# TensorE start-up of the SSD layer: semaphore gating of the dt projection and the first projection unit on the split weights

A Trainium2 kernel in raw Bass, reviewed for correctness before it was run.

## The reference

~~~python
import math
import jax, jax.numpy as jnp
from jax import lax
import numpy as np
D_MODEL = 1024
BATCH = 1
SEQ = 512
DEPTH = 2
N_MIXERS = 2
N_SSD_LAYERS = (DEPTH + 1) // 2
N_ATTN_LAYERS = DEPTH // 2
SSD_EXPAND = 2
SSD_D_INNER = SSD_EXPAND * D_MODEL
SSD_HEADDIM = 64
SSD_HEADS = SSD_D_INNER // SSD_HEADDIM
SSD_D_STATE = 128
SSD_GROUPS = 8
SSD_HPG = SSD_HEADS // SSD_GROUPS
SSD_CONV = 5
SSD_CHUNK = 128
SSD_GN = SSD_GROUPS * SSD_D_STATE
SSD_CONV_DIM = SSD_D_INNER + 2 * SSD_GN
SSD_IN_DIM = SSD_D_INNER + SSD_CONV_DIM + 2 * SSD_HEADS
ATTN_HEADS = 8
ATTN_HEAD_DIM = 64
ATTN_V_HEAD = 2 * ATTN_HEAD_DIM
ATTN_QK_DIM = ATTN_HEADS * 2 * ATTN_HEAD_DIM
ATTN_V_DIM = ATTN_HEADS * ATTN_V_HEAD
ATTN_IN_DIM = 2 * ATTN_QK_DIM + 2 * ATTN_V_DIM
Q_BLOCK = 128
REL_BUCKETS = 32
REL_MAX_DIST = 128
RMS_EPS = 1e-6
kernel_name = "bidir_hybrid_ssd_diffattn_trunk"
def rmsnorm(x, w):
    x32 = x.astype(jnp.float32)
    y = x32 * lax.rsqrt(jnp.mean(x32 * x32, axis=-1, keepdims=True) + RMS_EPS)
    return (y * w.astype(jnp.float32)).astype(x.dtype)
def t5_bucket(rel):
    nb = REL_BUCKETS // 2
    max_exact = nb // 2
    ret = (rel > 0).astype(jnp.int32) * nb
    n = jnp.abs(rel)
    nf = jnp.maximum(n, 1).astype(jnp.float32)
    large = max_exact + (jnp.log(nf / max_exact) / math.log(REL_MAX_DIST / max_exact)
                         * (nb - max_exact)).astype(jnp.int32)
    large = jnp.minimum(large, nb - 1)
    return ret + jnp.where(n < max_exact, n, large)
def ssd_chunked(xin, a, bm, cm):
    b, l, g, r, p = xin.shape
    c = l // SSD_CHUNK
    q = SSD_CHUNK
    X = xin.reshape(b, c, q, g, r, p)
    B = bm.reshape(b, c, q, g, SSD_D_STATE)
    C = cm.reshape(b, c, q, g, SSD_D_STATE)
    A = jnp.transpose(a.reshape(b, c, q, g, r), (0, 3, 4, 1, 2))
    a_cs = jnp.cumsum(A, axis=-1)
    seg = a_cs[..., :, None] - a_cs[..., None, :]
    mask = jnp.tril(jnp.ones((q, q), dtype=bool))
    L = jnp.where(mask, jnp.exp(jnp.minimum(seg, 0.0)), 0.0)
    y_diag = jnp.einsum('bclgn,bcsgn,bgrcls,bcsgrp->bclgrp', C, B, L, X)
    decay_states = jnp.exp(a_cs[..., -1:] - a_cs)
    states = jnp.einsum('bcsgn,bgrcs,bcsgrp->bcgrpn', B, decay_states, X)
    chunk_decay = jnp.exp(a_cs[..., -1])
    def step(carry, inp):
        s_c, d_c = inp
        new = carry * d_c[..., None, None] + s_c
        return new, carry
    init = jnp.zeros_like(states[:, 0])
    _, prev = lax.scan(step, init, (jnp.moveaxis(states, 1, 0), jnp.moveaxis(chunk_decay, -1, 0)))
    prev = jnp.moveaxis(prev, 0, 1)
    y_off = jnp.einsum('bclgn,bcgrpn,bgrcl->bclgrp', C, prev, jnp.exp(a_cs))
    return (y_diag + y_off).reshape(b, l, g, r, p).astype(xin.dtype)
def ssd_mixer(h, w_in, conv_w, conv_b, dt_bias, a_log, d_skip, norm_w, w_out):
    b, l, _ = h.shape
    proj = h @ w_in
    z, xbc, dt = jnp.split(proj, [SSD_D_INNER, SSD_D_INNER + SSD_CONV_DIM], axis=-1)
    half = SSD_CONV // 2
    xbc = lax.conv_general_dilated(xbc, conv_w[:, None, :], (1,), [(half, half)],
                                   dimension_numbers=('NWC', 'WIO', 'NWC'),
                                   feature_group_count=SSD_CONV_DIM)
    xbc = jax.nn.silu(xbc + conv_b)
    xs, bm, cm = jnp.split(xbc, [SSD_D_INNER, SSD_D_INNER + SSD_GN], axis=-1)
    xs = xs.reshape(b, l, SSD_GROUPS, SSD_HPG, SSD_HEADDIM)
    bm = bm.reshape(b, l, SSD_GROUPS, SSD_D_STATE)
    cm = cm.reshape(b, l, SSD_GROUPS, SSD_D_STATE)
    dt = jax.nn.softplus((dt.reshape(b, l, 2, SSD_HEADS) + dt_bias).astype(jnp.float32))
    a = -jnp.exp(a_log.astype(jnp.float32))
    def direction(d_idx, flip):
        dtg = dt[:, :, d_idx].reshape(b, l, SSD_GROUPS, SSD_HPG)
        xin = xs * dtg[..., None].astype(xs.dtype)
        aa = dtg * a[d_idx].reshape(SSD_GROUPS, SSD_HPG)
        B_, C_ = bm, cm
        if flip:
            xin, aa, B_, C_ = (jnp.flip(t, axis=1) for t in (xin, aa, B_, C_))
        y = ssd_chunked(xin, aa, B_, C_)
        return jnp.flip(y, axis=1) if flip else y
    y = direction(0, False) + direction(1, True) \
        + xs * d_skip.reshape(SSD_GROUPS, SSD_HPG)[:, :, None]
    y = y.reshape(b, l, SSD_D_INNER)
    y = rmsnorm(y * jax.nn.silu(z), norm_w)
    return y @ w_out
def diff_attn_mixer(h, w_in, q_norm, k_norm, lam_vec, subln, w_out, rel_bias, layer_idx):
    b, l, _ = h.shape
    proj = h @ w_in
    q, k, v, z = jnp.split(proj, [ATTN_QK_DIM, 2 * ATTN_QK_DIM, 2 * ATTN_QK_DIM + ATTN_V_DIM], axis=-1)
    q = rmsnorm(q.reshape(b, l, ATTN_HEADS, 2, ATTN_HEAD_DIM), q_norm) * (ATTN_HEAD_DIM ** -0.5)
    k = rmsnorm(k.reshape(b, l, ATTN_HEADS, 2, ATTN_HEAD_DIM), k_norm)
    v = v.reshape(b, l, ATTN_HEADS, ATTN_V_HEAD)
    lam_init = 0.8 - 0.6 * math.exp(-0.3 * layer_idx)
    lv = lam_vec.astype(jnp.float32)
    lam = jnp.exp(jnp.sum(lv[0] * lv[1])) - jnp.exp(jnp.sum(lv[2] * lv[3])) + lam_init
    nb = l // Q_BLOCK
    qblocks = jnp.moveaxis(q.reshape(b, nb, Q_BLOCK, ATTN_HEADS, 2, ATTN_HEAD_DIM), 1, 0)
    kpos = jnp.arange(l, dtype=jnp.int32)
    def block(args):
        qb, i = args
        qpos = i * Q_BLOCK + jnp.arange(Q_BLOCK, dtype=jnp.int32)
        bias = rel_bias[t5_bucket(kpos[None, :] - qpos[:, None])]
        bias = jnp.transpose(bias, (2, 0, 1)).astype(jnp.float32)
        s = jnp.einsum('bqhtd,bkhtd->bhtqk', qb, k).astype(jnp.float32) + bias[None, :, None]
        pr = jax.nn.softmax(s, axis=-1)
        attn = pr[:, :, 0] - lam * pr[:, :, 1]
        return jnp.einsum('bhqk,bkhe->bqhe', attn.astype(v.dtype), v)
    o = lax.map(block, (qblocks, jnp.arange(nb, dtype=jnp.int32)))
    o = jnp.moveaxis(o, 0, 1).reshape(b, l, ATTN_HEADS, ATTN_V_HEAD)
    o = rmsnorm(o, subln) * (1.0 - lam_init)
    o = o.reshape(b, l, ATTN_V_DIM) * jax.nn.silu(z)
    return o @ w_out
def setup_inputs(seed: int = 0) -> dict:
    key = jax.random.key(seed)
    ks = jax.random.split(key, 20)
    f32 = jnp.float32
    nrm = lambda k, shape, scale: jax.random.normal(k, shape, f32) * scale
    NS, NA = N_SSD_LAYERS, N_ATTN_LAYERS
    x = jax.random.normal(ks[0], (BATCH, SEQ, D_MODEL), f32)
    norm_w = 1.0 + nrm(ks[1], (DEPTH, D_MODEL), 0.1)
    ssd_w_in = nrm(ks[2], (NS, D_MODEL, SSD_IN_DIM), D_MODEL ** -0.5)
    ssd_conv_w = nrm(ks[3], (NS, SSD_CONV, SSD_CONV_DIM), SSD_CONV ** -0.5)
    ssd_conv_b = nrm(ks[4], (NS, SSD_CONV_DIM), 0.02)
    dt0 = jnp.exp(jax.random.uniform(ks[5], (NS, 2, SSD_HEADS), f32)
                  * (math.log(0.1) - math.log(0.001)) + math.log(0.001))
    ssd_dt_bias = dt0 + jnp.log(-jnp.expm1(-dt0))
    ssd_a_log = jnp.log(jax.random.uniform(ks[6], (NS, 2, SSD_HEADS), f32, 1.0, 16.0))
    ssd_d = 1.0 + nrm(ks[7], (NS, SSD_HEADS), 0.1)
    ssd_norm_w = 1.0 + nrm(ks[8], (NS, SSD_D_INNER), 0.1)
    ssd_w_out = nrm(ks[9], (NS, SSD_D_INNER, D_MODEL), SSD_D_INNER ** -0.5)
    attn_w_in = nrm(ks[10], (NA, D_MODEL, ATTN_IN_DIM), D_MODEL ** -0.5)
    attn_q_norm = 1.0 + nrm(ks[11], (NA, ATTN_HEAD_DIM), 0.1)
    attn_k_norm = 1.0 + nrm(ks[12], (NA, ATTN_HEAD_DIM), 0.1)
    attn_lambda = nrm(ks[13], (NA, 4, ATTN_HEAD_DIM), 0.1)
    attn_subln = 1.0 + nrm(ks[14], (NA, ATTN_V_HEAD), 0.1)
    attn_w_out = nrm(ks[15], (NA, ATTN_V_DIM, D_MODEL), ATTN_V_DIM ** -0.5)
    rel_bias = nrm(ks[16], (REL_BUCKETS, ATTN_HEADS), 0.5)
    return {"x": x, "norm_w": norm_w,
            "ssd_w_in": ssd_w_in, "ssd_conv_w": ssd_conv_w, "ssd_conv_b": ssd_conv_b,
            "ssd_dt_bias": ssd_dt_bias, "ssd_a_log": ssd_a_log, "ssd_d": ssd_d,
            "ssd_norm_w": ssd_norm_w, "ssd_w_out": ssd_w_out,
            "attn_w_in": attn_w_in, "attn_q_norm": attn_q_norm, "attn_k_norm": attn_k_norm,
            "attn_lambda": attn_lambda, "attn_subln": attn_subln, "attn_w_out": attn_w_out,
            "rel_bias": rel_bias}
def reference(x, norm_w, ssd_w_in, ssd_conv_w, ssd_conv_b, ssd_dt_bias, ssd_a_log, ssd_d,
              ssd_norm_w, ssd_w_out, attn_w_in, attn_q_norm, attn_k_norm, attn_lambda,
              attn_subln, attn_w_out, rel_bias):
    h = x
    for i in range(DEPTH):
        hn = rmsnorm(h, norm_w[i])
        j = i // N_MIXERS
        if i % N_MIXERS == 0:
            out = ssd_mixer(hn, ssd_w_in[j], ssd_conv_w[j], ssd_conv_b[j], ssd_dt_bias[j],
                            ssd_a_log[j], ssd_d[j], ssd_norm_w[j], ssd_w_out[j])
        else:
            out = diff_attn_mixer(hn, attn_w_in[j], attn_q_norm[j], attn_k_norm[j],
                                  attn_lambda[j], attn_subln[j], attn_w_out[j], rel_bias, i)
        h = h + out.astype(h.dtype)
    return h
_drawn_inputs = setup_inputs
def setup_inputs(seed=0):
    import zlib
    import numpy as np
    out = dict(_drawn_inputs(seed))
    spreads = {}
    factors = {'attn_q_norm': 3.129, 'attn_k_norm': 3.475, 'attn_lambda': 8.0}
    for name, (base, spread) in spreads.items():
        noise = np.random.default_rng([zlib.crc32(name.encode()), seed]).standard_normal(out[name].shape)
        drawn = base * np.exp(spread * noise) if base else spread * noise
        out[name] = __import__('jax').numpy.asarray(drawn.astype(out[name].dtype))
    for name, factor in factors.items():
        out[name] = (out[name] * factor).astype(out[name].dtype)
    return out
~~~

## The kernel before

This version passed the check below.

Parts that the change does not touch are left out, as marked.

~~~python
import math
from contextlib import ExitStack
from typing import NamedTuple
import numpy as np
import concourse.bass as bass
from concourse import mybir
F32 = mybir.dt.float32
F32R = mybir.dt.float32r
ALU = mybir.AluOpType
ACT = mybir.ActivationFunctionType
AXX = mybir.AxisListType.X
ds = bass.ds
P = 128
L = 512
NC = L // P
D = 1024
KT = D // P
EPS = 1e-6
RING = 4
AHEAD = 3
HEADS, HD, N = 32, 64, 128
GROUPS = 8
HPG = HEADS // GROUPS
GW = HPG * HD
DI = HEADS * HD
COL_X, COL_B, COL_C, COL_DT = DI, 2 * DI, 2 * DI + GROUPS * N, 2 * DI + 2 * GROUPS * N
TAPS = 5
CT = (DI + 2 * GROUPS * N) // P
GT = DI // P
SLOTS = 6
UNITS_SSD = GROUPS * SLOTS
UNITS_O1 = 2 * (DI // (2 * P))
AH = 8
SEG = 128
UPH = KT // 2
U_O1 = UNITS_SSD
U_AT = U_O1 + UNITS_O1
U_O2 = U_AT + AH * UPH
U_END = U_O2 + 2 * (AH // 2)
O2_UNITS = ((0, 0), (0, 1), (0, 2), (1, 0), (1, 1), (1, 2), (0, 3), (1, 3))
O2_SPLITS = {(AH, 0): 3, (AH, 2): 4, (AH, 4): 5, (AH + 1, 0): 6, (AH + 1, 2): 7}
LAM_INIT = 0.8 - 0.6 * math.exp(-0.3 * 1)
BUCKETS, MAX_DIST = 32, 128
BW = 2 * L - P
# ... lines 45 to 47 left out
PC_END = PC_D + GT
# ... lines 49 to 79 left out
def build(nc, x, norm_w, ssd_w_in, ssd_conv_w, ssd_conv_b, ssd_dt_bias, ssd_a_log, ssd_d,
# ... lines 81 to 83 left out
    with stack:
        def sb(name, shape, dt=F32, where=stack):
            return where.enter_context(nc.sbuf_tensor(name, shape, dt))
        def sem(name):
            return stack.enter_context(nc.semaphore(name))
# ... lines 89 to 107 left out
        BT = sb("BT", [P, L], F32, ssd)
# ... lines 109 to 154 left out
        bank = [stack.enter_context(nc.psum_tensor(f"bank{i}", [P, L], F32)) for i in range(8)]
        acs_rows = nc.dram_tensor("acs_rows", (2 * HEADS, L), F32).ap()
        exp_rows = nc.dram_tensor("exp_rows", (2, HEADS, L), F32).ap()
        bias_rows = nc.dram_tensor("bias_rows", (AH, 2 * L), F32).ap()
# ... lines 159 to 171 left out
        raw_in = [sem(f"raw_in{i}") for i in range(RING)]
        hi_done, lo_done, unit_done = sem("hi_done"), sem("lo_done"), sem("unit_done")
        evac, conv_done, tan_done, silu_done = sem("evac"), sem("conv_done"), sem("tan_done"), sem("silu_done")
        tr_done, x_nat_in, rows_in, mask_done, exp_done, m_done = (
# ... lines 176 to 277 left out
        def _(sp):
            def free_raw(u):
                after(sp, lo_done, u.plus(1 - RING).u)
            def ssd_loads(m, half, slots=range(SLOTS)):
                it = m * 2 + 1 + half
# ... lines 283 to 356 left out
        def _(pool):
# ... lines 358 to 384 left out
            def split_lo(u):
                s = u.slot
                pool.wait_ge(hi_done, u.u + 1)
                nc.gpsimd.tensor_tensor(w_lo[:, s, :], w_raw[:, s, :], f32(w_hi[:, s, :]), ALU.subtract)\
                    .then_inc(lo_done, 1)
            pool.wait_ge(dtw_hi, 1)
            pool.wait_ge(hn_nat, NC)
# ... lines 392 to 501 left out
        def _(act):
            own = Own(act, own_a)
            def split_hi(u):
# ... lines 505 to 507 left out
                if isinstance(u.m, int) and u.u == 3:
                    act.wait_ge(dt_mm, 1)
                nc.scalar.copy(w_hi[:, s, :], w_raw[:, s, :]).then_inc(hi_done, 1)
            for dst, src in par_rows[:3]:
                act.dma_start(dst, src).then_inc(par_in, 16)
# ... lines 513 to 797 left out
        def _(dve):
            own = Own(dve, own_v)
            V = nc.vector
# ... lines 801 to 1003 left out
            OWN_V = 2 * (4 * (TAPS - 2) + 3 + 6)
            with dve.Fori(1, 3) as m:
                own.enter(m - 1, OWN_V)
                ssd_iteration(m, 0)
                ssd_iteration(m, 1)
            own.leave(2)
            ssd_iteration(3, 0)
            ssd_iteration(3, 1, range(2))
            for t in range(2 * SLOTS - 2, GT):
                gated_lo(t)
            dve.wait_ge(bias_out, 16)
            dve.wait_ge(ssq_mm, 1)
            V.tensor_scalar(small[:, 12:16], bank[4][:, 0:NC], 0.25 / DI, EPS, ALU.mult, ALU.add)\
                .then_inc(ssq_sb, 1)
            def next_lo(k):
                dve.wait_ge(hT_hi, k + 1)
                V.scalar_tensor_tensor(hn_lo[:, k, :], bank[k][:, :], par[:, PC_N1 + k:PC_N1 + k + 1],
                                       f32(hn_hi[:, k, :]), ALU.mult, ALU.subtract).then_inc(hT_lo, 1)
            dve.wait_ge(rstdy, 1)
            dve.wait_ge(xres_in, 16 * NC)
            for hf in range(2):
                dve.wait_ge(unit_done, U_O1 + (hf + 1) * UNITS_O1 // 2)
                for c in range(NC):
                    part = h[:, c, hf * 512:hf * 512 + 512]
                    V.scalar_tensor_tensor(part, bank[4 * hf + c][:, :], small[:, 16 + c:17 + c], part,
                                           ALU.mult, ALU.add).then_inc(h_half, 1)
                if hf == 0:
                    for k in range(NC):
                        next_lo(k)
            dve.wait_ge(h_ss, 2 * NC)
            own(V.tensor_tensor(small[:, 28:32], small[:, 20:24], small[:, 24:28], ALU.add))
            V.tensor_scalar(small[:, 32:36], small[:, 28:32], 1.0 / D, EPS, ALU.mult, ALU.add).then_inc(h_ms, 1)
            for k in range(NC, KT):
                next_lo(k)
            dve.wait_ge(att_in, 96)
            V.scalar_tensor_tensor(chan[:, 3:4], chan[:, 0:1], float(HD) ** -0.5, chan[:, 1:2],
                                   ALU.mult, ALU.mult)
            own(V.tensor_tensor(lamv[:, 0::2, :], lamv[:, 0::2, :], lamv[:, 1::2, :], ALU.mult))
            V.tensor_scalar(chan[:, 2:3], chan[:, 2:3], 0.5 * (1.0 - LAM_INIT), None, ALU.mult)\
                .then_inc(att_consts, 1)
            V.reduce_sum(stat[:, 60:62], lamv[:, 0::2, :], axis=AXX).then_inc(att_consts, 1)
            dve.wait_ge(sp_a, 7)
            own(V.tensor_tensor(stat[:, 62:63], stat[:, 60:61], stat[:, 61:62], ALU.subtract))
            own(V.tensor_scalar(stat[:, 63:64], stat[:, 62:63], -1.0, -LAM_INIT, ALU.mult, ALU.add))
            neg_lam = stat[:, 63:64]
            def biased(hd, q, par_):
                w = wbias[:, par_, :]
                w = bass.AP(tensor=w.tensor, offset=w.offset + L - 1 + q * P, ap=[w.ap[0], [-1, L]])
                after(dve, e_done, (hd * NC + q) * 2)
                dve.wait_ge(s_done, (hd * NC + q) * 2 + 2)
                V.memset(stat[:, 34:35], 0.0)
                for j in range(2):
                    ins = V.tensor_tensor_reduce(
                        out=sbias[:, j, :], in0=bank[4 + j][:, :], in1=w, scale=1.0,
                        scalar=-3.0e38, op0=ALU.add, op1=ALU.max, accum_out=stat[:, 32 + j:33 + j])
                own(ins)
                V.tensor_scalar(stat[:, 36:38], stat[:, 32:34], -1.0, None, ALU.mult).then_inc(smax, 1)
            def combine(hd, q, par_):
                dve.wait_ge(e_done, (hd * NC + q) * 2 + 2)
                after(dve, t_done, hd * NC + q - 1)
                total = stat[:, SUM0 + par_ * NC + q:SUM0 + par_ * NC + q + 1]
                own(V.reciprocal(stat[:, 45:46], stat[:, 41:42]))
                own(V.tensor_scalar(stat[:, 46:47], stat[:, 45:46], total, neg_lam, ALU.mult, ALU.mult))
                V.scalar_tensor_tensor(am[:, q % 2, :], ex[:, 1, :], stat[:, 46:47], ex[:, 0, :],
                                       ALU.mult, ALU.add).then_inc(a_done, 1)
            def probs_lo(hd, q):
                dve.wait_ge(at_hi, hd * NC + q + 1)
                V.tensor_tensor(aT_lo[:, :, q * P:(q + 1) * P], by_block(bank[6]),
                                f32(aT_hi[:, :, q * P:(q + 1) * P]), ALU.subtract).then_inc(at_lo, 1)
            def stage_ops(m, half, s, has):
                it = m * 2 + 2 + half
                one, two = (half + 1) % 2, half
                if s == 0 and has(1):
                    dve.wait_ge(qk_sqd, it)
                    own(V.reduce_sum(stat[:, 64:80], qk_sq[:, :, :].rearrange("p c (s n) -> p (c s) n", n=HD),
                                     axis=AXX))
                    V.tensor_scalar(stat[:, 0:16], stat[:, 64:80], 1.0 / HD, EPS, ALU.mult, ALU.add)\
                        .then_inc(qk_ms, 1)
                if s == 1 and has(2):
                    biased(it - 2, 2, two)
                    probs_lo(it - 2, 1)
                if s == 2:
                    if has(1):
                        qk = qkvz[:, :, 0:2 * SEG].rearrange("p c (s n) -> p c s n", n=HD)
                        dve.wait_ge(qk_rs, it)
                        dve.wait_ge(qkvz_in, it * NC)
                        V.tensor_tensor(qk, qk, stat[:, 16:32].rearrange("p (c s) -> p c s", c=NC)
                                        .unsqueeze(3).to_broadcast([P, NC, 4, HD]), ALU.mult).then_inc(qk_ready, 1)
                    if has(2):
                        combine(it - 2, 2, two)
                if s == 3:
                    if has(2):
                        biased(it - 2, 3, two)
                        probs_lo(it - 2, 2)
                    if has(3):
                        total = stat[:, SUM0 + one * NC:SUM0 + (one + 1) * NC]
                        V.scalar_tensor_tensor(stat[:, 88:92], total, EPS, total, ALU.mult, ALU.mult)
                        dve.wait_ge(o_sqd, it - 2)
                        own(V.reduce_sum(stat[:, 56:60], o_sq[:, :, :], axis=AXX))
                        V.scalar_tensor_tensor(stat[:, 48:52], stat[:, 56:60], 1.0 / SEG, stat[:, 88:92],
                                               ALU.mult, ALU.add).then_inc(o_ms, 1)
                if s == 4:
                    if has(2):
                        combine(it - 2, 3, two)
                    if has(1):
                        for j in range(2):
                            dve.wait_ge(qk_hi, (it - 1) * 2 + j + 1)
                            if j == 0:
                                V.scalar_tensor_tensor(qT_lo[:, 0, :], bank[4][:, :], chan[:, 3:4], f32(qT_hi[:, 0, :]),
                                                       ALU.mult, ALU.subtract).then_inc(qk_lo, 1)
                            else:
                                V.tensor_tensor(qT_lo[:, 1, :], bank[5][:, :], f32(qT_hi[:, 1, :]),
                                                ALU.subtract).then_inc(qk_lo, 1)
                    if has(3):
                        dve.wait_ge(o_rs, it - 2)
                        after(dve, ot_done, it - 3)
                        for c in range(NC):
                            ins = V.scalar_tensor_tensor(o_nat[:, c, :], bank[7][:, c * SEG:(c + 1) * SEG],
                                                         stat[:, 52 + c:53 + c], gate[:, one, c, :],
                                                         ALU.mult, ALU.mult)
                        ins.then_inc(og_done, 1)
                if s == 5:
                    if has(1):
                        biased(it - 1, 0, one)
                    if has(3):
                        dve.wait_ge(ot_hi, it - 2)
                        V.scalar_tensor_tensor(oT_lo_flat[:, ds((it - 3) * L, L)], bank[7][:, :], chan[:, 2:3],
                                               f32(oT_hi_flat[:, ds((it - 3) * L, L)]),
                                               ALU.mult, ALU.subtract).then_inc(ot_lo, 1)
                    if has(2):
                        probs_lo(it - 2, 3)
                if s == 6 and has(1):
                    dve.wait_ge(ztan_done, it)
                    V.scalar_tensor_tensor(gate[:, one, :, :], ztan[:, :, :], 1.0, qkvz[:, :, 3 * SEG:4 * SEG],
                                           ALU.add, ALU.mult).then_inc(gate_done, 1)
                    combine(it - 1, 0, one)
                if s == 7 and has(1):
                    biased(it - 1, 1, one)
                    combine(it - 1, 1, one)
                    probs_lo(it - 1, 0)
            def head_iteration(m, half, it=None):
                def has(back):
                    return it is None or 0 <= it - back < AH
                for s in range(8):
                    if s == 4 and has(1):
                        dve.wait_ge(bias_in[(half + 1) % 2], (m + 1) * 16 + 16 * half)
                    stage_ops(m, half, s, has)
            for it in range(4):
                head_iteration(it // 2 - 1, it % 2, it)
            OWN_H = 2 * (4 * (1 + 2) + 2)
            with dve.Fori(1, 3) as m:
                own.enter(m - 1, OWN_H)
                head_iteration(m, 0)
                head_iteration(m, 1)
            own.leave(2)
            for it in range(AH, AH + 3):
                head_iteration(it // 2 - 1, it % 2, it)
            for hf in range(2):
                for c in range(NC):
                    dve.wait_ge(out_mm, hf * NC + c + 1)
                    if hf == 0:
                        dve.wait_ge(part_done, c + 1)
                    part = out_sb[:, c, hf * 512:hf * 512 + 512]
                    V.tensor_tensor(part, bank[4 - 4 * hf + c][:, :], part, ALU.add).then_inc(res_done, 1)
        @block.tensor
        def _(pe):
            T = nc.tensor
            passes = ((0, 0), (0, 1), (1, 0))
            def product(dst, a, b, first, last):
                for n, (i, j) in enumerate(passes):
                    ins = T.matmul(dst, a[i], b[j], start=first and n == 0, stop=last and n == 2)
                return ins
            def col(pair_, k, c):
                return tuple(t[:, k, c * P:(c + 1) * P] for t in pair_)
            hn = (hn_hi, hn_lo)
            pe.wait_ge(consts, 1)
            for _ in range(20):
                T.transpose(bank[6][:, 0:P], ident[:, :], ident[:, :])
            pe.wait_ge(consts, 2)
            pe.wait_ge(par_in, 48)
            pe.wait_ge(par_in_p, 48)
            pe.wait_ge(par_fix, 1)
            T.transpose(bank[7][:, 0:P], stage[:, 0:P], ident[:, :])
            T.transpose(bank[7][:, P:P + 112], stage[0:112, P:2 * P], ident[0:112, 0:112]).then_inc(par_t, 1)
            def x_columns(c, ks):
                pe.wait_ge(hn_nat, c + 1)
                for k in ks:
                    if c == NC - 1 and k == KT // 2:
                        pe.wait_ge(hn_half, 1)
                    ins = T.transpose(bank[k][:, c * P:(c + 1) * P], xs[:, c, k * P:(k + 1) * P], ident[:, :])
                    if c == NC - 1:
                        ins.then_inc(hn_t, 1)
            x_columns(0, range(KT - 1))
            x_columns(1, range(KT - 1))
            pe.wait_ge(par_done, 1)
            x_columns(0, (KT - 1,))
            x_columns(1, (KT - 1,))
            x_columns(2, range(KT))
            x_columns(3, range(KT))
            pe.wait_ge(dtw_lo, 1)
            pe.wait_ge(lo_done, 1)
            for k in range(KT):
                pe.wait_ge(hn_done, max(k, 1) + 1)
                for n, b in enumerate((hn_hi, hn_lo)):
                    ins = T.matmul(bank[1][:, :], w_hi[:, 3, k * P:(k + 1) * P], b[:, k, :],
                                   start=k == 0 and n == 0, stop=k == KT - 1 and n == 1)
                if k == KT - 1:
                    ins.then_inc(dt_mm, 1)
                T.matmul(bank[0][:, :], w_hi[:, 0, k * P:(k + 1) * P], hn_hi[:, k, :], start=k == 0, stop=False)
            def dt_columns():
                pe.wait_ge(dt_sb, 1)
                for c in range(NC):
                    ins = T.matmul(bank[3][:, c * 2 * HEADS:(c + 1) * 2 * HEADS], tmp[:, c * P:(c + 1) * P],
                                   fold[:, :], start=True, stop=True)
                ins.then_inc(dt_t, 1)
            def acs_sums():
                pe.wait_ge(sp_v, 3)
                for d, mask in enumerate((upto, from_)):
                    T.matmul(bank[6][:, d * P:(d + 1) * P], mask[:, :], da[:, :, d, :], start=True, stop=True)
                T.matmul(bank[6][:, 256:512], ones[:, :], flat(da), start=True, stop=True).then_inc(acs_mm, 1)
            def acs_columns():
                pe.wait_ge(acs_sb, 1)
                for c in range(NC):
                    ins = T.transpose(bank[5][0:2 * HEADS, c * P:(c + 1) * P],
                                      acs[:, c, :, :].rearrange("p d n -> p (d n)"), ident[:, :])
                ins.then_inc(acs_t, 1)
            def project(m, half, slot, at=None, between=None):
                u = ssd_unit(m, half, slot)
                pe.wait_ge(lo_done, u.u + 1)
                after(pe, silu_done, u.u - 1)
                for k in range(KT):
                    w = tuple(t[:, u.slot, k * P:(k + 1) * P] for t in (w_hi, w_lo))
                    ins = product(bank[u.c % 2][:, :], w, (hn_hi[:, k, :], hn_lo[:, k, :]), k == 0, k == KT - 1)
                    if k == at:
                        between()
                ins.then_inc(unit_done, 1)
            def scan_ops(g, slot, half):
                last_g = isinstance(g, int) and g == GROUPS - 1
                if slot == 0:
                    pe.wait_ge(silu_done, g * SLOTS + 2)
                    after(pe, off_used, g * 4)
                    for i in range(2):
                        for c in (2 * i, 2 * i + 1):
                            for j in range(2):
                                ins = T.transpose(bank[2 + i][:, (c % 2) * GW + j * P:(c % 2) * GW + (j + 1) * P],
                                                  xT[:, half, j, c * P:(c + 1) * P], ident[:, :])
                        ins.then_inc(tr_done, 1)
                if slot == 1:
                    if isinstance(g, int) and g == 0:
                        pe.wait_ge(erows_sb, 1)
                        pe.wait_ge(sp_a, 6)
                    pe.wait_ge(silu_done, g * SLOTS + 4)
                    for c in range(NC):
                        ins = T.transpose(bank[4][:, c * P:(c + 1) * P], BT[:, c * P:(c + 1) * P], ident[:, :])
                    ins.then_inc(tr_done, 1)
                    for c in range(NC):
                        ins = T.matmul(bank[5][:, c * P:(c + 1) * P], BT[:, c * P:(c + 1) * P],
                                       CTr[:, c * P:(c + 1) * P], start=True, stop=True)
                    ins.then_inc(tr_done, 1)
                if slot == 2:
                    pe.wait_ge(xdec_done, g * 2 + 2)
                    pe.wait_ge(x_nat_in, g * 3 + 3)
                    after(pe, g_done, g * 2)
                    if last_g:
                        pe.wait_ge(sum_done, g * HPG + HPG)
                    for k in range(3):
                        b = bank[state_banks(g)[k]]
                        for d, (c, i) in enumerate(((k, k), (3 - k, 2 - k))):
                            ins = T.matmul(b[:, d * GW:(d + 1) * GW], B_nat[:, c, :], x_dec[:, d, i, :],
                                           start=True, stop=True)
                        ins.then_inc(st_done, 1)
                if slot == 3:
                    pe.wait_ge(m_done, g * HPG + HPG)
                    if last_g:
                        pe.wait_ge(prev_done, g + 1)
                    for j in range(2):
                        for c in range(NC):
                            for i in range(2):
                                r = 2 * j + i
                                ins = T.matmul(bank[6 + j][i * HD:(i + 1) * HD, c * P:(c + 1) * P],
                                               x_nat[:, c, r * HD:(r + 1) * HD], rows[:, r, c * P:(c + 1) * P],
                                               start=True, stop=True)
                                if c == NC - 1:
                                    ins.then_inc(diag_done, 1)
                if slot == 3 or slot == 4 and last_g:
                    pe.wait_ge(prev_done, g + 1)
                    for n in range(4) if not last_g else range(2) if slot == 3 else range(2, 4):
                        d, j, b = off_part(g, n)
                        if slot == 4:
                            pe.wait_ge(off_used, g * 4 + n - 1)
                        for k in range(3):
                            c = (k + 1, 2 - k)[d]
                            ins = T.matmul(b[:, c * P:(c + 1) * P], prev[:, k, d, j * P:(j + 1) * P],
                                           CTr[:, c * P:(c + 1) * P], start=True, stop=True)
                        ins.then_inc(off_done, 1)
            def out_half(u, first_bank, kp, last, ready=None):
                for kk in range(2):
                    k = 2 * kp + kk
                    if ready is not None:
                        pe.wait_ge(ready, k + 1)
                    w = tuple(t[:, u.slot, kk * 512:kk * 512 + 512] for t in (w_hi, w_lo))
                    for c in range(NC):
                        ins = product(bank[first_bank + c][:, :], gated(k, c), w, k == 0, last and kk == 1)
                ins.then_inc(unit_done, 1)
            def gated(k, c):
                return col(hn, k, c) if k < KT else col((oT_hi, oT_lo), k - KT, c)
            def out_unit(n):
                hf, kp = divmod(n, UNITS_O1 // 2)
                u = fixed(U_O1 + n)
                if n == 0:
                    pe.wait_ge(silu_done, UNITS_SSD)
                    pe.wait_ge(x_nat_in, (GROUPS - 1) * 3 + 2)
                pe.wait_ge(lo_done, u.u + 1)
                if hf == 1 and kp == 0:
                    pe.wait_ge(ssq_sb, 1)
                out_half(u, 4 * hf, kp, kp == UNITS_O1 // 2 - 1, ready=gs_done if hf == 0 else None)
            def next_t(k):
                for c in range(NC):
                    ins = T.transpose(bank[k][:, c * P:(c + 1) * P], h[:, c, k * P:(k + 1) * P], ident[:, :])
                ins.then_inc(hT_done, 1)
            def ssd_iteration(m, half, slots=range(SLOTS), scan=True):
                beside = isinstance(m, int) and m * 2 + half == GROUPS - 1
                for slot in range(SLOTS):
                    if slot in slots:
                        project(m, half, slot)
                    elif beside:
                        out_unit(slot - 2)
                    if scan:
                        scan_ops(m * 2 + half, slot, half)
            for k in range(KT):
                T.matmul(bank[0][:, :], w_hi[:, 0, k * P:(k + 1) * P], hn_lo[:, k, :], start=False, stop=False)
                ins = T.matmul(bank[0][:, :], w_lo[:, 0, k * P:(k + 1) * P], hn_hi[:, k, :],
                               start=False, stop=k == KT - 1)
                if k == 1:
                    dt_columns()
            ins.then_inc(unit_done, 1)
            project(-1, 1, 3, 5, acs_sums)
            project(-1, 1, 4, 1, acs_columns)
            project(-1, 1, 5)
            ssd_iteration(0, 0)
            ssd_iteration(0, 1)
            with pe.Fori(1, 3) as m:
                ssd_iteration(m, 0)
                ssd_iteration(m, 1)
            ssd_iteration(3, 0)
            ssd_iteration(3, 1, range(2))
            for n in range(SLOTS - 2, UNITS_O1):
                out_unit(n)
                if n == 6:
                    pe.wait_ge(sq_done, 2 * GROUPS)
                    for c in range(NC):
                        ins = T.matmul(bank[4][:, c:c + 1], sq_acc[:, c * P:(c + 1) * P], ones[:, 0:1],
                                       start=True, stop=True)
                    ins.then_inc(ssq_mm, 1)
                if n == 12:
                    pe.wait_ge(h_half, NC)
                    for k in range(NC):
                        next_t(k)
            pe.wait_ge(hT_lo, NC)
            def head_unit_part(u, it_free, p, kk):
                if kk == 0:
                    pe.wait_ge(lo_done, u.u + 1)
                k = 2 * p + kk
                w = tuple(t[:, u.slot, kk * 512:kk * 512 + 512] for t in (w_hi, w_lo))
                for c in range(NC):
                    if k == 0:
                        after(pe, qkvz_in, it_free + c + 1)
                    ins = product(bank[c][:, :], col(hn, k, c), w, k == 0, k == KT - 1)
                if kk == 1:
                    ins.then_inc(unit_done, 1)
            def scores(hd, q):
                pe.wait_ge(qk_lo, hd * 2 + 2)
                after(pe, smax, hd * NC + q)
                for j in range(2):
                    rs = slice(j * HD, (j + 1) * HD)
                    a = (qT_hi[rs, 0, q * P:(q + 1) * P], qT_lo[rs, 0, q * P:(q + 1) * P])
                    product(bank[4 + j][:, :], a, (qT_hi[rs, 1, :], qT_lo[rs, 1, :]), True, True)\
                        .then_inc(s_done, 1)
            def probs_t(hd, q):
                pe.wait_ge(a_done, hd * NC + q + 1)
                after(pe, at_lo, hd * NC + q)
                for c in range(NC):
                    ins = T.transpose(bank[6][:, c * P:(c + 1) * P], am[:, q % 2, c * P:(c + 1) * P], ident[:, :])
                ins.then_inc(t_done, 1)
            def values(hd, par_):
                pe.wait_ge(at_lo, hd * NC + NC)
                pe.wait_ge(v_lo_done, hd + 1)
                after(pe, ot_lo, hd)
                for c in range(NC):
                    ins = product(bank[7][:, :], (v_hi[:, par_, c, :], v_lo[:, par_, c, :]),
                                  (aT_hi[:, c, :], aT_lo[:, c, :]), c == 0, c == NC - 1)
                ins.then_inc(pv_done, 1)
            def o_natural(hd):
                pe.wait_ge(o_copied, hd + 1)
                for c in range(NC):
                    ins = T.transpose(bank[7][:, c * P:(c + 1) * P], o_chan[:, c * P:(c + 1) * P], ident[:, :])
                ins.then_inc(o_back, 1)
            def o_channels(hd):
                pe.wait_ge(og_done, hd + 1)
                for c in range(NC):
                    ins = T.transpose(bank[7][:, c * P:(c + 1) * P], o_nat[:, c, :], ident[:, :])
# ... lines 1405 to 1441 left out
            def out2(n, kk, rows_, done=None):
                hf, kp = O2_UNITS[n]
                u = fixed(U_O2 + n)
                k = 2 * kp + kk
                pe.wait_ge(lo_done, u.u + 1)
                pe.wait_ge(ot_lo, k + 1)
                w = tuple(t[:, u.slot, kk * 512:kk * 512 + 512] for t in (w_hi, w_lo))
# ... lines 1449 to 1522 left out
INPUTS = ["x", "norm_w", "ssd_w_in", "ssd_conv_w", "ssd_conv_b", "ssd_dt_bias", "ssd_a_log", "ssd_d",
          "ssd_norm_w", "ssd_w_out", "attn_w_in", "attn_q_norm", "attn_k_norm", "attn_lambda",
          "attn_subln", "attn_w_out", "rel_bias"]
def kernel(**inputs):
# ... lines 1527 to 1532 left out
    for name in INPUTS:
        a = _np.ascontiguousarray(inputs[name])
        arrays[f"in_{name}"] = a
        args.append(nc.dram_tensor(f"in_{name}", a.shape, _mybir.dt.from_np(a.dtype), kind="ExternalInput").ap())
    out = nc.dram_tensor("out", arrays["in_x"].shape, _mybir.dt.float32, kind="ExternalOutput").ap()
# ... lines 1538 to 1541 left out
~~~

## The change

The first projection is computed as three passes over weights and activations split into a rounded high part and a residual low part. The opening TensorE loop takes its weights only from `w_hi`: the dt columns in slot 3 and unit 0 in slot 0. The change gates that loop on ScalarE's high-part copy instead of GpSimd's residual. TensorE can then begin the dt projection while the residual of unit 0 is still being formed.

~~~diff
--- before.py
+++ after.py
@@ -1200,9 +1200,9 @@
             x_columns(1, (KT - 1,))
             x_columns(2, range(KT))
             x_columns(3, range(KT))
             pe.wait_ge(dtw_lo, 1)
-            pe.wait_ge(lo_done, 1)
+            pe.wait_ge(hi_done, 1)
             for k in range(KT):
                 pe.wait_ge(hn_done, max(k, 1) + 1)
                 for n, b in enumerate((hn_hi, hn_lo)):
                     ins = T.matmul(bank[1][:, :], w_hi[:, 3, k * P:(k + 1) * P], b[:, k, :],
~~~

## The check

The check is the build for the chip, then a run in the instruction-level simulator with its race detector on. The run must end, and the outputs must be finite and agree with the reference within bounds. The ways it can end:

A. it passes
B. a data race: two accesses to the same memory (SBUF, PSUM or DRAM) that nothing orders, a PSUM bank conflict among them
C. a semaphore race: a wait that different increments can meet, or an increment or clear that is not ordered with a wait and can change what the wait sees
D. deadlock or hang: instructions wait on each other for ever, whether the build finds the cycle, the simulator stops, or the run times out
E. NaN or inf turns up in an output or on the way
F. wrong values: finite, but they differ from the reference by more than the check allows
G. a read of memory that was never written or still holds another tile's data, or an access out of bounds
H. the build refuses the kernel: no space, an operand or instruction that the hardware rules do not allow, or a check of the builder such as low-precision accumulation
I. the chip stops the program with an error

## The review, before the run

**What the new wait covers.** `split_hi` ends in `nc.scalar.copy(w_hi[:, s, :], w_raw[:, s, :]).then_inc(hi_done, 1)`. ACT makes these increments in unit order, so `hi_done >= 1` means `w_hi[:, 0, :]` is written. The first k loop reads `w_hi[:, 3, ...]`, `w_hi[:, 0, ...]`, `hn_hi` and `hn_lo`.
- Slot 3 is covered by `pe.wait_ge(dtw_lo, 1)`. Its later overwrite by unit 3 is held by `act.wait_ge(dt_mm, 1)`.
- The activations are covered by `pe.wait_ge(hn_done, max(k, 1) + 1)`, which reaches 8 at k = 7.

For this loop the substitution is sound.

**What the old wait also covered.** Unit 0 does not go through `project`, which has its own `pe.wait_ge(lo_done, u.u + 1)`. Its remaining two passes are written out by hand after the function definitions:

`T.matmul(bank[0][:, :], w_hi[:, 0, ...], hn_lo[:, k, :], start=False, stop=False)`
`ins = T.matmul(bank[0][:, :], w_lo[:, 0, ...], hn_hi[:, k, :], ...)`

The second line reads `w_lo[:, 0, :]`. GpSimd writes that tile in `split_lo`, whose only completion signal is `.then_inc(lo_done, 1)`. The removed line was the only visible TensorE wait on `lo_done` ahead of this read. No wait precedes the k = 0 matmul inside this loop. `dt_columns()` waits on `dt_sb`, but only after the k = 1 matmuls. The next `lo_done` wait is in `project(-1, 1, 3, 5, acs_sums)`, after all eight reads.

**Could another semaphore order it indirectly?** These are the main candidates before k = 0:
- `dtw_lo`: apparently signalled by GpSimd. It would help only if `split_lo` of unit 0 came earlier in that queue. Right after the definition of `split_lo` the pool code runs `pool.wait_ge(dtw_hi, 1)` and `pool.wait_ge(hn_nat, NC)`. That points to the dt residual first and unit 0 next. The old pair of TensorE waits, `dtw_lo` then `lo_done`, fits that order.
- `hi_done >= 1`: this is the input to `split_lo`, so it precedes the write and says nothing about its end.
- `hn_done`: the activation split reads PSUM banks, which GpSimd cannot access (the Trainium skill, "PSUM — Partial Sum Buffer"). It therefore comes from ACT or DVE, and nothing shown makes those wait for unit 0's residual.
- `hn_nat`, `hn_half`, `par_done`, `consts`: all belong to earlier stages.

So the pool write of `w_lo[:, 0, :]` and the TensorE read at k = 0 appear to have no path between them.

**Timing.** The residual covers 1024 elements per partition. At about 2.6 cycles per element for a two-input op (the Trainium skill, "GPSIMD Engine Reference"), it takes roughly 2.2 µs. The first TensorE loop issues 24 matmuls of 512 columns, each gated by `hn_done`. At about 0.2 µs or more each that is around 5 µs. In simulated time the residual probably lands first, so finite and correct numbers are likely. A detector that follows semaphore order would still report the pair.

**Found safe.**
- Deadlock: `hi_done` rises no later than `lo_done` did, and `dt_mm` is still signalled before unit 3.
- Counts: no increment was added or removed, and `hi_done` has one producer engine in fixed order.
- Bank 0: `start=k == 0` opens the group, and the later passes use `start=False`, closing at the last k. That is unchanged.
- Ring reuse: `free_raw` and later units still use `lo_done`. `unit_done` for unit 0 still follows its last matmul.
- Shapes, dtypes and numerics are unchanged.

**Least trusted place.** It is the `w_lo[:, 0, ...]` matmul at k = 0 of the hand-written second loop. The residual doubt is the hidden pool order in lines 392 onward.

Chances: A 12%, B 79%, C 2%, D 1%, E 1%, F 2%, G 2%, H 0.5%, I 0.5%.

Forecast: B

## The result

The version failed with a data race.

~~~text
RaceCondition: Single-core race (core 0)
READ(w_lo) without proper synchronization with prior op WRITE(w_lo) which is Pool instruction #27, but this READ is only synchronized with Pool instructions through #26.
Prior Instruction I-536 :  PL TensorTensor wait:S[hi_done]>=1 out=[dt.float32r@w_lo_set:[[4096, 128], [1, 1024]]] in=[dt.float32@w_raw_set:[[4096, 128], [1, 1024]], dt.float32@w_hi_set:[[4096, 128], [1, 1024]]] op=AluOpType.subtract  update:S[lo_done]++1
Current Instruction I-5068 :  PE Matmult out=[dt.float32@bank0_set:[[512, 128], [1, 512]]] in=[dt.float32r@hn_hi_set:[[4096, 128], [1, 512]], dt.float32r@w_lo_set:[[4096, 128], [1, 128]]] start_tensor_calc=False stop_tensor_calc=False tile_size=(128, 128) tile_position=(0, 0) 
~~~

## The repair

A later version passed the same check. Against the failing version:

~~~diff
--- before.py
+++ after.py
@@ -1324,18 +1324,19 @@
             def ssd_iteration(m, half, slots=range(SLOTS), scan=True):
                 beside = isinstance(m, int) and m * 2 + half == GROUPS - 1
                 for slot in range(SLOTS):
                     if slot in slots:
                         project(m, half, slot)
                     elif beside:
                         out_unit(slot - 2)
                     if scan:
                         scan_ops(m * 2 + half, slot, half)
+            pe.wait_ge(lo_done, 1)
             for k in range(KT):
                 T.matmul(bank[0][:, :], w_hi[:, 0, k * P:(k + 1) * P], hn_lo[:, k, :], start=False, stop=False)
                 ins = T.matmul(bank[0][:, :], w_lo[:, 0, k * P:(k + 1) * P], hn_hi[:, k, :],
                                start=False, stop=k == KT - 1)
                 if k == 1:
                     dt_columns()
             ins.then_inc(unit_done, 1)
             project(-1, 1, 3, 5, acs_sums)
             project(-1, 1, 4, 1, acs_columns)
~~~

## Why

The first TensorE loop takes its weights from `w_hi` and not from `w_lo`: `w_hi[:, 3, ...]` and `w_hi[:, 0, ...]`. For its slot 0 reads `pe.wait_ge(hi_done, 1)` is enough, because ScalarE's copy into `w_hi` carries `.then_inc(hi_done, 1)`.

The old line `pe.wait_ge(lo_done, 1)` had a second duty further down. Unit 0 is not computed by `project`, which waits for `lo_done` itself. Its last passes are written by hand after the function definitions, and one of them is `ins = T.matmul(bank[0][:, :], w_lo[:, 0, k * P:(k + 1) * P], hn_hi[:, k, :],`. The early wait stood ahead of this later read in TensorE's stream, so it had covered that read as well. The change removed that cover and put nothing in its place.

The order of events is as follows.
1. ScalarE copies unit 0 into `w_hi` and raises `hi_done` to 1.
2. That one increment releases two engines. GpSimd passes `pool.wait_ge(hi_done, u.u + 1)` with `u.u` = 0 and starts the subtract into `w_lo[:, 0, :]`. TensorE passes its new wait and enters the first loop.
3. In the code shown, only the subtract's `.then_inc(lo_done, 1)` reports that the residual has landed. TensorE next waits on `lo_done` in `project(-1, 1, 3, 5, acs_sums)`, after the whole hand-written loop.

The tool message matches this. The writer is a Pool `TensorTensor` with `wait:S[hi_done]>=1` and `update:S[lo_done]++1`. Since the wait is `u.u + 1`, that is unit 0. The reader is a PE `Matmult` into `bank0` with `hn_hi` and `w_lo` as inputs, which is the second line of the hand-written loop. The message says the read is ordered only through Pool instruction #26, while the write is #27. TensorE therefore has some ordering with GpSimd, but it stops one instruction short of the residual.

The repair is one line, `pe.wait_ge(lo_done, 1)`, placed directly before the second loop. The only increment of `lo_done` shown is the one on the subtract, so a count of 1 means unit 0's residual is written. The wait stands before all eight reads of `w_lo[:, 0, ...]`. It adds the missing edge from writer to reader, so it cures the fault and does not merely quiet the detector. The first loop keeps `hi_done`, so the dt projection may still start before the residual is finished. Every other line in the repair is unchanged context. Putting `lo_done` back in the first wait also removes the race: that is the version before the change, which passed.

Some points are not settled. The message does not name Pool #26. It may be the instruction that raises `dtw_lo`, since TensorE waits for that semaphore just before, but the pool code after line 391 is left out. The message gives no offset into `w_lo`, so the trip `k` of the reported matmul cannot be read from it. Nor does it say whether the values read in that run were wrong, since the message reports only missing order.

## On a chip

On a chip this is a real missing dependency: the Trainium skill, "Trainium Architecture — The Big Picture", says the engines run in parallel, synchronise only through semaphores, and that unsynced access to the same memory is a hazard. If TensorE reached the read first, it would multiply whatever slot 0 of `w_lo` held and add a wrong low-part term to `bank[0]`, with no wait to stop it. Whether this would happen often is not run; the first loop's 24 matmuls of 512 columns probably give the residual time to land, so the harm would depend on timing.

## The review in hindsight

The forecast was right and named the pair: GpSimd's write of unit 0's `w_lo` and its read in the hand-written loop. The message does not confirm that the reported trip was k = 0. The deciding step was to ask "What the old wait also covered" after finding the new wait sound for its own loop. Reading on to the hand-written passes showed that unit 0 bypasses `project` and that "No wait precedes the k = 0 matmul inside this loop".

The second useful step was to go through the remaining semaphores for an indirect path. The review inferred that `dtw_lo` would help only if unit 0's residual came earlier in the pool queue, and that the visible waits pointed the other way. The message, with order through #26 and the write at #27, bears out that no path reached the residual, though it does not identify #26.

The timing paragraph kept the letter right. It held that the numbers would probably be correct and that a detector following semaphore order would still object, which separated B from F. No real flaw stands out.

## What to carry to other kernels

When a wait is weakened or exchanged for an earlier signal, follow that engine's stream past the next loop, up to the next wait on the old semaphore for at least the same count, and list every read and write in between. Pay most attention to hand-unrolled first units that skip the helper holding the usual wait. If only a later part needs the stronger signal, place that wait directly before the later part, as the repair does. A likely favourable timing is no ordering, and here the race detector reported the pair all the same.
